# A change to a kernel

A Trainium2 kernel in raw Bass. Each change is traced through the code before it is run; then its result is given, and at the end why.

## The inputs

From the reference program:

~~~python
D_MODEL = 1024
BATCH = 1
SEQ = 512
DEPTH = 1
MEM_LEN = 256
CONV_W = 512
CONV_WIDTH = 3
ATT_HEADS = 8
ATT_DH = 64
ATT_W = ATT_HEADS * ATT_DH
MOBA_BLOCK = 256
MOBA_TOPK = 3
Q_CHUNK = 16
MEM_HEADS = 4
MEM_DH = 128
MEM_W = MEM_HEADS * MEM_DH
NUM_BUCKETS = 32
MAX_EXACT = NUM_BUCKETS // 2
MAX_DISTANCE = 1024
D_FF = 2816
FFN_CONV_WIDTH = 3
N_BRANCHES = 3
RMS_EPS = 1e-6
NEG = -1e30
IN_SPLITS = [CONV_W, CONV_W, CONV_W, ATT_W, ATT_W, ATT_W, MEM_W, D_MODEL, D_MODEL, D_MODEL]
IN_COLS = sum(IN_SPLITS)
IN_OFFSETS = list(np.cumsum(IN_SPLITS)[:-1])
HG_HEADS = 4
HG_DK = 128
HG_DV = 128
HG_WIDTH = HG_HEADS * HG_DV
SA_HEADS = 4
SA_DH = 64
SA_WIDTH = SA_HEADS * SA_DH
MEM_DH_2 = 64
MEM_WIDTH = MEM_HEADS * MEM_DH_2
MIX_WIDTH = HG_WIDTH + SA_WIDTH + MEM_WIDTH
IDX_HEADS = 8
IDX_DH = 64
TOPK_MAX = 256
N_MEM = 256
D_FF_2 = -(-8 * D_MODEL // (3 * 256)) * 256
CHUNK = 64
Q_BLOCK = 128
EPS = 1e-6
IN_WIDTH = sum(IN_SIZES)
f32 = jnp.float32
def setup_inputs(seed=0):
    out = dict(first_inputs(seed))
    for name, value in second_inputs(seed + 1).items():
        if name != "x":
            out[name + "_2"] = value
    return out
def setup_inputs(seed=0):
    import zlib
    import numpy as np
    out = dict(_drawn_inputs(seed))
    spreads = {}
    factors = {'g_mem': 7.573,
     'b_gate': 8.0,
     'ffn_conv_b': 5.857,
     'norm_mix_2': 6.531,
     'norm_mem_2': 41.967,
     'norm_ffn_2': 16.492,
     'hg_out_gain_2': 21.643,
     'sa_q_gain_2': 141.559,
     'sa_k_gain_2': 97.483,
     'mem_q_gain_2': 37.76,
     'mem_k_gain_2': 46.289}
    for name, (base, spread) in spreads.items():
        noise = np.random.default_rng([zlib.crc32(name.encode()), seed]).standard_normal(out[name].shape)
        drawn = base * np.exp(spread * noise) if base else spread * noise
        out[name] = __import__('jax').numpy.asarray(drawn.astype(out[name].dtype))
    for name, factor in factors.items():
        out[name] = (out[name] * factor).astype(out[name].dtype)
    return out
~~~

## The kernel

This version passes the check below. Parts that the changes do not touch are left out, as marked.

~~~python
import math
from contextlib import ExitStack
import numpy as np
import concourse.bass as bass
from concourse import mybir
F32 = mybir.dt.float32
F32R = mybir.dt.float32r
U8 = mybir.dt.uint8
ACT = mybir.ActivationFunctionType
ALU = mybir.AluOpType
AX = mybir.AxisListType
P = 128
D = 1024
KT = D // P
S = 512
TT = S // P
M = 256
MT = M // P
SLOT = 2048
COLS = SLOT // KT
DFF = 2816
FT = DFF // P
HEADS, DH = 8, 64
MHEADS, MDH = 4, 128
NB, NB_EXACT, NB_DIST = 32, 16, 1024
HG, HDK = 4, 128
SAH = 4
IDXH = 8
# ... lines 29 to 33 left out
VEC = {}
# ... lines 35 to 47 left out
FIRST = {}
_at = 0
for _name, _n in LOADS:
    FIRST[_name] = _at
# ... lines 52 to 66 left out
LEVEL_LOADS = ("sq", "sk", "mq", "sv")
# ... lines 68 to 82 left out
IW_SCALE = IDXH ** -0.5 * 64 ** -0.5
# ... lines 84 to 94 left out
class Slot:
    def __init__(self, bank, before, ready, load, per=0, ready_per=0):
        self.bank, self.before, self.ready, self.load = bank, before, ready, load
        self.per, self.ready_per = per, ready_per
def plan_banks():
    used, told = [0] * 8, [0] * 8
    slot = {}
    def use(key, bank, load=None):
        if load is None:
            told[bank] += 1
        slot[key] = Slot(bank, used[bank], told[bank] if load is None else load + 1, load)
        used[bank] += 1
    def tiles(name, n, banks=(0, 1, 2, 3), first=None, per=1):
        for t in range(n):
            last = first is not None and t % per == per - 1
            use((name, t), banks[t % len(banks)], first + t // per if last else None)
    def together(name, first):
        for t in range(4):
            use((name, t), (4, 5, 2, 3)[t], {1: first, 3: first + 1}.get(t))
    def loop(name, banks, times, ends, loads):
        own = [b for c, b in enumerate(banks) if c not in ends]
        for c, b in enumerate(banks):
            if c in ends:
                slot[name, c] = Slot(b, used[b] + banks[:c].count(b), ends[c] + 1, ends[c], banks.count(b), loads)
            else:
                earlier = [x for e, x in enumerate(banks[:c]) if e not in ends].count(b)
                slot[name, c] = Slot(b, used[b] + banks[:c].count(b), told[b] + earlier + 1, None, banks.count(b),
# ... lines 122 to 126 left out
    def norm(k):
        use(("sum", k), 7)
        use(("spread", k), 7)
    def attention(kind, n):
        for s in range(n):
            w = UNIT0[kind] + s
            if kind == "mem_2":
                use(("S", w), S_BANKS_2[(s // 2 if s < SAH * TT else s + 1) % 3])
            else:
                use(("S", w), S_BANKS[s % 4] if kind == "mem" else S_BANKS[s % 3])
            use(("T", w), T_BANK)
            use(("O", w), O_BANK_2 if kind == "att" and s // 2 % 2 else O_BANK)
    tiles("mem_k", 4, first=0, per=2)
    tiles("mem_v", 4, (4, 5, 2, 3), first=2, per=2)
    use(("spread", "mem"), 6)
    tiles("qm", 4, first=FIRST["qm"], per=2)
    use(("spread", "x"), 6)
    tiles("bias", 2, (4, 5))
    attention("mem", MHEADS * TT)
    tiles("v", 8, (2, 3), first=FIRST["v"], per=4)
    tiles("turn_mem", 4)
    tiles("q", 4, first=FIRST["q"], per=2)
    tiles("k", 4, first=FIRST["k"], per=2)
    attention("att", HEADS * TT)
    tiles("cc", 4, (2, 3), first=FIRST["cc"], per=2)
    tiles("cv", 4, (2, 3), first=FIRST["cv"], per=2)
    tiles("cb", 4, (2, 3), first=FIRST["cb"], per=2)
    tiles("turn_att", 4)
    loop("branch", [0, 1, 2, 3, 4, 5, 6, 7] * 2, 3,
         {c: FIRST["branch"] + m for m, c in enumerate((1, 3, 7, 9, 11, 15))}, 6)
    tiles("w_out", KT, first=FIRST["w_out"], per=2)
    norm("mix")
    use(("mem_k2", 0), 6, FIRST["mem_k2"])
    together("up_first", FIRST["up"])
    norm("ffn")
    tiles("up_second", 4, first=FIRST["up"] + 2, per=2)
    loop("up", [0, 1, 2, 3], FT // 2 - 2, {1: FIRST["up"] + 4, 3: FIRST["up"] + 5}, 2)
    loop("down", [0, 1, 2, 3], 2, {1: FIRST["down"] + 2, 3: FIRST["down"] + 5}, 6)
    norm("down")
# ... lines 166 to 175 stand in the diff
    tiles("hq", 4, first=FIRST["hq"], per=2)
    for t in range(16):
        use((LEVEL_LOADS[t // 4], t % 4), t % 3, FIRST["sq"] + t // 4 if t % 4 == 3 else None)
    for name in TURNS.values():
        tiles(name, 2, (3,))
    tiles("self", HG, (4, 5, 6, 7))
    for lv in range(LEVELS):
        tiles(("level", lv), 2, (4 + 2 * (lv % 2), 5 + 2 * (lv % 2)))
    attention("mem_2", 2 * SAH * TT)
    tiles("hi", 8, (2, 3), first=FIRST["hi"], per=4)
    tiles("hg", 8, (2, 3), first=FIRST["hg"], per=4)
    tiles("turn_kd", TT - 1, (TAIL_BANK,))
    tiles("state", TT - 1, (TAIL_BANK,))
    tiles("o_hg", TT, (TAIL_BANK,))
    tiles("turn_mix", KT)
    tiles("w_out_2", KT, (4, 5, 0, 1), first=FIRST["w_out_2"], per=2)
# ... lines 192 to 195 left out
    return slot
class Chain:
    def __init__(self, engine, sem):
        self.engine, self.sem, self.n, self.add = engine, sem, 0, 0
# ... lines 200 to 209 left out
def build(nc, A, out):
    slot = plan_banks()
    ctx = ExitStack()
    with ctx:
# ... lines 214 to 218 left out
        h_hi = at("h_hi", 16 * K, [KT, S], F32R)
        h_lo = at("h_lo", 32 * K, [KT, S], F32R)
# ... lines 221 to 230 left out
        ident = at("ident", small + 2816, [P])
        ones = at("ones", small + 3328, [P])
        st = at("st", small + 3840, [6, 16])
# ... lines 234 to 236 left out
        rms = at("rms", AR + 96 * K, [S])
# ... lines 238 to 277 left out
        g_tok = [at("g_tok0", AR + 64 * K, [TT, COLS]), at("g_tok1", AR + 26 * K, [TT, COLS])]
# ... lines 279 to 285 left out
        iw = at("iw", AR + 31 * K + 512, [TT, IDXH])
# ... lines 287 to 289 left out
        ik = [at(f"ik{s}", AR + (40 + 2 * s) * K, [S]) for s in range(2)]
        relu = [at(f"relu{s}", AR + (44 + 2 * s) * K, [S]) for s in range(2)]
        iwT = at("iwT", AR + 16 * K, [S])
# ... lines 293 to 307 left out
        th = [at(f"th{s}", AR + (24 + s) * K, [COLS]) for s in range(2)]
# ... lines 309 to 315 left out
        bank = [ctx.enter_context(nc.psum_tensor(f"bank{b}", [P, 512], F32)) for b in range(8)]
        def sem(name):
            return ctx.enter_context(nc.semaphore(name))
# ... lines 319 to 323 left out
        bank_free = [sem(f"bank_free{b}") for b in range(8)]
# ... lines 325 to 348 left out
        act_gate = sem("act_gate")
        prod = sem("prod")
        a_up = sem("a_up")
        a_down = sem("a_down")
        relu_used = sem("relu_used")
        heads_sq = sem("heads_sq")
        heads_ms = sem("heads_ms")
        heads_norm = sem("heads_norm")
        log_in, log_ready, log_used = sem("log_in"), sem("log_ready"), sem("log_used")
        hq_ready = sem("hq_ready")
        rms_col = sem("rms_col")
        up_ready, low_ready, z_ready, prefix_ready = sem("up_ready"), sem("low_ready"), sem("z_ready"), sem("prefix_ready")
        suffix_ready, kk_ready = sem("suffix_ready"), sem("kk_ready")
# ... lines 362 to 367 stand in the diff
        def vcol(name, j):
            return vec[:, VEC[name] + j:VEC[name] + j + 1]
        def turn(key, i=None):
            return slot[key].before if i is None else slot[key].before + slot[key].per * i
        def completion(key, i=None):
            s_ = slot[key]
            value = s_.ready if i is None else s_.ready + s_.ready_per * i
            return (bank_ready[s_.bank] if s_.load is None else w_used), value
        def scores(w):
            unit, _, _, keys = UNITS[w]
            return slice(w % 2 * M, (w % 2 + 1) * M) if unit == "mem_2" else slice(0, keys)
        def values(w, width):
            return slice(w % 2 * width, (w % 2 + 1) * width) if w >= UNIT0["att"] else slice(0, width)
        def B(key):
            return bank[slot[key].bank]
        @block.sync
        def _(sp):
# ... lines 385 to 408 left out
            def lead_piece(c):
                piece = slice(PIECES[c], PIECES[c + 1])
                sp.dma_start(lead[:, piece, :, :], A["lead"][:, piece, :, :]).then_inc(lead_in[c], 16)
            def x_half(c):
                half = slice(c * KT // 2, (c + 1) * KT // 2)
# ... lines 414 to 420 left out
            sp.dma_start(ident[:, :], A["ident"]).then_inc(const_in, 16)
# ... lines 422 to 431 left out
            sp.wait_ge(bank_free[slot["bias", 1].bank], turn(("bias", 1)) + 1)
# ... lines 433 to 446 left out
            stream(FIRST["down"] + 2, FIRST["idx"] + 1)
# ... lines 448 to 450 left out
            stream(FIRST["idx"] + 1, NLOADS)
            for j in range(KT):
                sp.wait_ge(bank_free[j % 4], turn(("down_2", j % 4), j // 4) + 1)
# ... lines 454 to 456 left out
        def _(pool):
# ... lines 458 to 461 left out
            pool.wait_ge(bank_free[O_BANK], turn(("O", UNIT0["att"] - 1)) + 1)
# ... lines 463 to 471 left out
            pool.wait_ge(bank_free[slot["spread", "x_2"].bank], turn(("spread", "x_2")) + 1)
# ... lines 473 to 478 left out
            pool.wait_ge(*completion(("turn_km", 1)))
# ... lines 480 to 485 left out
        def _(act):
            link = Chain(act, act_step)
            n = {"sq": 0, "heads": 0, "x": 0}
            def ready(key, i=None):
                act.wait_ge(*completion(key, i))
            def frees(key, ins):
                ins.then_inc(bank_free[slot[key].bank], 1)
            def round_w(m, i=None, per=0):
# ... lines 494 to 502 left out
                nc.scalar.activation(w_hi[PLACE[m]][:, :], raw[m % 2][:, :], ACT.Copy).then_inc(hi_ready, 1)
# ... lines 504 to 508 left out
            def root(width, sem_in, value):
                act.wait_ge(sem_in, value)
                nc.scalar.activation(st[:, 1, 0:width], st[:, 0, 0:width], ACT.Sqrt).then_inc(root_ready, 1)
            def norm_root(name, tokens):
                root(tokens // P, bank_free[7], turn(("sum", name)) + 1)
            def raised(hi, src, gain, j):
                nc.scalar.activation(hi, src, ACT.Copy, scale=vcol(gain, j)).then_inc(rounded, 1)
# ... lines 516 to 519 left out
            def tokens_out(name, dst, first=0, count=TT):
                for t in range(first, first + count):
                    ready((name, t))
                    frees((name, t), nc.scalar.activation(dst(t), B((name, t))[:, 0:COLS], ACT.Copy,
                                                          scale=st[:, 5, t % TT:t % TT + 1]))
            def turned(name, tiles, dst, scale=1.0):
                for j in tiles:
                    ready((name, j))
                    nc.scalar.activation(dst(j), B((name, j))[:, :], ACT.Copy, scale=scale).then_inc(rounded, 1)
            def attention(kind, count, between=None):
                rb, tb = (row, pT) if kind in ("mem", "att") else (row_2, pT_2)
                for s in range(count + LAG):
# ... lines 532 to 540 left out
                    if s < count:
# ... lines 542 to 552 left out
                        scale = MDH ** -0.5 if kind == "mem" else 1.0
                        if kind == "mem_2":
                            scale = q_root[:, int(unit == "mem_2"), 0, SAH * i + h:SAH * i + h + 1]
# ... lines 556 to 564 left out
            def wait_own(key):
                act.wait_ge(bank_free[slot[key].bank], turn(key) + 1)
# ... lines 567 to 569 left out
            for c in range(3):
                act.wait_ge(lead_in[c], 16)
                piece = slice(PIECES[c], PIECES[c + 1])
                nc.scalar.activation(w_hi[0][:, :].rearrange("p (k c) -> p k c", k=KT)[:, piece, :], lead[:, piece, 1, :],
                                     ACT.Copy).then_inc(hi_ready if c == 2 else hi_piece, 1)
# ... lines 575 to 597 left out
            act.wait_ge(rms_col, 1)
            for m in range(2):
                for t in (2 * m, 2 * m + 1):
                    ready(("mem_v", t))
                    frees(("mem_v", t), nc.scalar.activation(mv[:, t % 2, m * COLS:(m + 1) * COLS],
                                                             B(("mem_v", t))[:, 0:COLS], ACT.Copy,
                                                             scale=st[:, 5, 8 + t % 2:9 + t % 2]))
# ... lines 605 to 628 left out
            for t in range(4):
                wait_own(("cb", t))
                nc.scalar.activation(br_hi[:, t, :], cy[:, t, :], ACT.Copy).then_inc(rounded, 1)
            def merged_hi(j):
                act.wait_ge(merge_add, 4 + 16 + j + 1)
                nc.scalar.activation(br_hi[:, j, :], merged[:, j, :], ACT.Copy).then_inc(rounded, 1)
            def gates(i, last=False):
                for half in range(2):
                    for m in range(3):
                        round_w(FIRST["branch"] + 3 * half + m + 1, i, 6)
                        for t in range(2 * m, 2 * m + 2) if m < 2 else ():
                            c = 8 * half + t
                            act.wait_ge(bank_free[slot["branch", c].bank], turn(("branch", c), i) + 1)
# ... lines 642 to 652 left out
            for m in range(4):
# ... lines 654 to 656 left out
                for j in (2 * m, 2 * m + 1):
# ... lines 658 to 661 left out
                    frees(("w_out", j), nc.scalar.activation(mixed[:, j, :], B(("w_out", j))[:, :], ACT.Copy))
# ... lines 663 to 666 left out
            def next_input(gain, j):
                n["x"] += 1
                act.wait_ge(x_ready, n["x"])
                raised(h_hi[:, j, :], x[:, j, :], gain, j)
# ... lines 671 to 678 left out
            keep_rms("ffn", rms)
            def up_turn(name, it, i=None):
                for m in range(2):
# ... lines 682 to 685 left out
                    for c in (2 * m, 2 * m + 1):
                        key = (name, c)
                        act.wait_ge(bank_free[slot[key].bank], turn(key, i) + 1)
# ... lines 689 to 691 left out
                        nc.scalar.activation(y[c][:, :], tap[c % 2][:, :], ACT.Identity,
                                             bias=vec[:, bass.ds(j + VEC["ffn_conv_b"], 1)],
                                             scale=vec[:, bass.ds(j + (VEC["ffn_conv_w"] + 2 * 2 * FT), 1)]
# ... lines 695 to 699 left out
                for c in range(2):
                    act.wait_ge(prod, 2 * it + (c + 1))
                    nc.scalar.activation(a_hi[:, bass.ds(1024 * it + 512 * c, 512)], y[2 + c][:, :], ACT.Copy
# ... lines 703 to 708 left out
            for g in range(4):
# ... lines 710 to 718 left out
                for j in (2 * g, 2 * g + 1):
                    ready(("down", j % 4), j // 4)
                    squares(B(("down", j % 4))[:, :])
                    frees(("down", j % 4), nc.scalar.activation(down[:, j * S:(j + 1) * S], B(("down", j % 4))[:, :],
                                                                ACT.Copy))
            norm_root("down", S + M)
            round_w(FIRST["idx"])
            act.wait_ge(rms_col, 3)
            def memory_out(key, t, bank_cols, dst, last):
                ready(key)
                ins = nc.scalar.activation(dst[:, t, :], B(key)[:, bank_cols], ACT.Copy,
                                           scale=st[:, 5, 10 + t:11 + t])
                if last:
                    frees(key, ins)
            for t in range(MT):
                memory_out(("mem_k2", 0), t, slice(t * M, (t + 1) * M), km_tok, t == MT - 1)
            for j in range(2):
                next_input("norm_mix_2", j)
            for t in range(MT):
                memory_out(("mem_v2", t), t, slice(0, M), vm, True)
            for j in range(2, KT):
                next_input("norm_mix_2", j)
            wait_own(("mem_k2", 0))
            head_squares(km_tok[:, :, :], km_sq[:, :, :])
            head_root(MT * SAH)
# ... lines 744 to 757 stand in the diff
                    ready(("turn_km", f))
                    ins = nc.scalar.activation(kmT[odd][rows_, f, :], B(("turn_km", f))[rows_, 0:M], ACT.Copy,
# ... lines 760 to 765 stand in the diff
                    act.wait_ge(relu_used, w - 1)
                keys = P * (i + 1)
                frees(("idx", w), nc.scalar.activation(relu[w % 2][:, 0:keys], B(("idx", w))[:, 0:keys], ACT.Relu))
            def turned_heads(name, dst, gain):
                for f in range(2):
                    ready((name, f))
                    if name == "turn_sk":
                        nc.scalar.activation(dst[0][0:64, f, :], B((name, f))[0:64, :], ACT.Copy,
                                             scale=vcol(gain, 0)[0:64, :])
                        frees((name, f), nc.scalar.activation(dst[1][64:P, f, :], B((name, f))[64:P, :], ACT.Copy,
                                                              scale=vcol(gain, 0)[64:P, :]))
                        continue
                    frees((name, f), nc.scalar.activation(dst[:, f, :], B((name, f))[:, :], ACT.Copy,
                                                              scale=vcol(gain, 0)))
            round_w(FIRST["hf"] + 1)
            for m in range(2):
                round_w(FIRST["hf"] + m + 2)
                for t in (2 * m, 2 * m + 1):
                    wait_own(("hf", t))
# ... lines 785 to 787 left out
            link(nc.scalar.activation(abs_z[:, :], abs_z[:, :], ACT.Exp, scale=-1.0))
# ... lines 789 to 797 left out
            nc.scalar.activation(kk[:, :], sfx[:, :], ACT.Exp, scale=-1.0).then_inc(kk_ready, 1)
            for lv in range(LEVELS):
# ... lines 800 to 808 left out
                nc.scalar.activation(pairs(z[lv % 2])[:, :, 0, :], pairs(sfx)[:, :, 0, :], ACT.Exp, scale=-1.0
# ... lines 810 to 821 left out
                if lv == LEVELS - 1:
                    act.wait_ge(suffix_ready, LEVELS)
                    ready(("self", HG - 1))
                    nc.scalar.activation(kk[:, :], sfx[:, :], ACT.Exp, scale=-1.0).then_inc(decayed, 1)
# ... lines 826 to 831 left out
            def value_gate_tail(s):
                if s % 2 == 0 and 2 <= s <= 16:
                    if s == 2:
                        ready((("level", LEVELS - 1), 1))
                    tokens_out("hi", lambda t: v_hg[:, t % 4, t // 4 * COLS:(t // 4 + 1) * COLS], first=s // 2 - 1,
                               count=1)
                if s % 2 == 0 and 18 <= s <= 32:
# ... lines 839 to 842 left out
                    half_ = st[:, 5, 12 + t % TT:13 + t % TT]
                    nc.scalar.activation(g_tok[t // TT][:, t % TT, :],
                                         B(("hg", t))[:, 0:COLS], ACT.Copy, scale=half_)
                    if t >= 2:
                        act.wait_ge(gate_done, t - 1)
                    ins = nc.scalar.activation(th[t % 2][:, :], B(("hg", t))[:, 0:COLS], ACT.Tanh, scale=half_)
                    frees(("hg", t), ins)
# ... lines 850 to 854 left out
                if TAIL <= s < TAIL + 3:
                    c = s - TAIL
                    ready(("turn_kd", c))
                    frees(("turn_kd", c), nc.scalar.activation(kT[:, c, :, :], B(("turn_kd", c))[:, :]
                                                               .rearrange("p (h d) -> p h d", d=HDK), ACT.Copy))
                if TAIL + 6 <= s < TAIL + 10:
# ... lines 861 to 866 left out
                    frees(("o_hg", c), nc.scalar.activation(mix[:, c, MIX_HG:MIX_SA], B(("o_hg", c))[:, :], ACT.Copy))
# ... lines 868 to 884 left out
            def up_2_turn(name, i=None):
# ... lines 886 to 888 left out
                for c in range(2):
                    act.wait_ge(bank_free[slot[name, c].bank], turn((name, c), i) + 1)
# ... lines 891 to 905 left out
        def _(dve):
            link = Chain(dve, dve_step)
            n = {"sum": 0, "root": 0, "low": 0, "heads": 0}
            def ready(key, i=None):
                dve.wait_ge(*completion(key, i))
            def frees(key, ins):
                ins.then_inc(bank_free[slot[key].bank], 1)
            def wait_free(key, i=None):
                dve.wait_ge(bank_free[slot[key].bank], turn(key, i) + 1)
# ... lines 915 to 951 left out
            def norm_scale(name, tokens, keep=None, extra=0):
# ... lines 953 to 958 left out
                if extra:
                    nc.vector.tensor_copy(st[:, 5, 10:12], st[:, 2, tokens // P:width]).then_inc(rms_col, 1)
                if keep is not None:
# ... lines 962 to 965 left out
                    ins.then_inc(rms_col, 1)
                make_diag(tokens // P)
            def low_part(lo, src, hi, key=None):
# ... lines 969 to 971 left out
                if key is not None:
                    dve.wait_ge(split, n["low"])
                    dve.sem_inc(bank_free[slot[key].bank], 1)
# ... lines 975 to 1016 left out
            def attention(kind, count, bias_of, dst, between=None):
                rb = row if kind in ("mem", "att") else row_2
                for s in range(count + LAG + 1):
# ... lines 1020 to 1030 left out
                    elif s < count:
# ... lines 1032 to 1035 left out
                        scale = -1.0
                        if kind == "mem_2":
                            scale = q_root[:, 0, 1, SAH * i + h:SAH * i + h + 1]
                        if UNITS[w][0] == "mem":
                            link(nc.vector.reduce_max(mx[:, w % 8, 0:1], S_, AX.X))
                            scale = -MDH ** -0.5
# ... lines 1042 to 1050 left out
                    if s >= LAG + 1 and kind != "mem":
                        w = UNIT0[kind] + s - LAG - 1
                        if w % 2:
# ... lines 1054 to 1058 left out
                            nc.vector.tensor_tensor(
# ... lines 1060 to 1062 left out
                                ).then_inc(bank_free[slot["O", w].bank], 2)
# ... lines 1064 to 1077 left out
            def token_norm(tokens, first, keep):
# ... lines 1079 to 1084 left out
                nc.vector.tensor_copy(st[:, 5, keep:keep + count], st[:, 2, 0:count]).then_inc(rms_col, 1)
# ... lines 1086 to 1103 left out
            for j in range(KT):
# ... lines 1105 to 1107 left out
                if j in (4, 6):
                    for t in (2, 3) if j == 4 else (0, 1):
                        dve.wait_ge(bank_free[6], turn(("spread", "mem")) + 1)
# ... lines 1111 to 1175 left out
            def merges(i, last=False):
                for half in range(2):
# ... lines 1178 to 1186 left out
                    for t in range(4):
# ... lines 1188 to 1192 left out
                        dve.sem_inc(bank_free[4 + t], 1)
# ... lines 1194 to 1276 left out
            dve.wait_ge(bank_free[3], turn(("down", 3), 1) + 1)
# ... lines 1278 to 1281 left out
            split_w(FIRST["idx"])
            def head_norm(src, sq, tokens, keep=None):
# ... lines 1284 to 1286 left out
                heads = lambda a: a[:, :, :].rearrange("p t (h d) -> p (t h) d", d=64)
                link(nc.vector.tensor_reduce(st[:, 0, 0:width], heads(sq), AX.X, ALU.add))
                link(nc.vector.tensor_scalar(st[:, 0, 0:width], st[:, 0, 0:width], 1.0 / 64, EPS, ALU.mult, ALU.add))
                dve.sem_inc(heads_ms, 1)
                inverse_root(width)
                if keep is not None:
                    link(nc.vector.tensor_copy(q_root[:, keep, 0, :], st[:, 2, :]))
                    link(nc.vector.tensor_scalar(q_root[:, keep, 1, :], st[:, 2, :], -1.0, None, ALU.mult))
                    return
                nc.vector.tensor_tensor(heads(src), heads(src), st[:, 2, 0:width].unsqueeze(2)
                                        .to_broadcast([P, width, 64]), ALU.mult).then_inc(heads_norm, 1)
            head_norm(km_tok, km_sq, M)
            norm_scale("x_2", S, keep=0)
            split_w(FIRST["hf"])
# ... lines 1301 to 1312 stand in the diff
            dve.wait_ge(mask_in, 32)
            wait_free(("iw", 0))
            for w, (i, h) in enumerate(IDX):
                keys = P * (i + 1)
                wait_free(("idx", w))
                if w:
                    dve.wait_ge(relu_used, w)
                nc.vector.scalar_tensor_tensor(out=sel[:, i, 0:keys], in0=relu[w % 2][:, 0:keys],
                                               scalar=iw[:, i, h:h + 1], in1=sel[:, i, 0:keys], op0=ALU.mult,
                                               op1=ALU.add).then_inc(relu_used, 1)
            dve.wait_ge(relu_used, len(IDX))
            for i in range(1, TT):
                link(nc.vector.tensor_tensor(sel[:, i, P * i:P * (i + 1)], sel[:, i, P * i:P * (i + 1)], causal[:, :],
                                             ALU.add))
            def top_keys(first, last):
                for r in range(first, last):
                    i, step = 1 + r // (TOPK // 8), r % (TOPK // 8)
                    scores = sel[:, i, 0:P * (i + 1)]
                    link(nc.vector.max(st[:, 4, 0:8], scores))
                    link(nc.vector.match_replace(scores, in_to_replace=st[:, 4, 0:8], in_values=scores,
# ... lines 1333 to 1335 left out
            for m in range(2):
                if m == 0:
                    split_w(FIRST["hf"] + 1)
                for t in (2 * m, 2 * m + 1):
                    ready(("hf", t))
                    normal("hf", t, lf[:, t * S:(t + 1) * S])
                split_w(FIRST["hf"] + m + 2)
# ... lines 1343 to 1358 left out
            nc.vector.tensor_scalar(st[:, 5, 12:16], st[:, 5, 0:4], 0.5, None, ALU.mult).then_inc(half_rms, 1)
            def keep(h, lv, key):
                ready(key)
                frees(key, nc.vector.copy_predicated(
# ... lines 1363 to 1365 left out
            def keep_level(lv):
                l_, rows = 1 << lv, slice(0, LEVEL_ROWS[lv])
                for c in range(2):
# ... lines 1369 to 1375 left out
                    if lv == LEVELS - 1:
                        frees(key, nc.vector.tensor_copy(upper, made))
                        continue
                    frees(key, nc.vector.copy_predicated(
# ... lines 1380 to 1409 left out
            def value_gate_tail(s):
# ... lines 1411 to 1422 left out
                if TAIL + 3 <= s < TAIL + 6:
# ... lines 1424 to 1434 left out
                    dve.sem_inc(bank_free[slot["state", c].bank], 1)
# ... lines 1436 to 1471 left out
            for j in range(2, KT):
                if j < 6:
                    low_gained(mo_lo[:, j, :], B(("turn_mix", j))[:, :], "hg_out_gain", mo_hi[:, j, :], 0)
                    dve.wait_ge(split, n["low"])
                    dve.sem_inc(bank_free[slot["turn_mix", j].bank], 1)
# ... lines 1477 to 1527 left out
        def _(pe):
            n = {"diag": 0, "heads": 0}
            def claim(key, i=None):
                if slot[key].before or i is not None:
                    pe.wait_ge(bank_free[slot[key].bank], turn(key, i))
            def done(key, ins):
                ins.then_inc(completion(key)[0], 1)
            def weights(m, i=None, per=0):
                pe.wait_ge(lo_ready, m + 1 if i is None else m + 1 + per * i)
            def product(o, lh, ll, rh, rl, first, last):
                nc.tensor.matmul(o, lh, rh, start=first, stop=False)
                nc.tensor.matmul(o, lh, rl, start=False, stop=False)
                return nc.tensor.matmul(o, ll, rh, start=False, stop=last)
            def w(m, hi, ktiles=KT):
                return (w_hi if hi else w_lo)[PLACE[m]][:, :].rearrange("p (k c) -> p k c", k=ktiles)
            def feature_tile(o, m, c, ah, al, tokens=S, ktiles=KT, fresh=None, first=True, last=True, kk_=None,
                             inside=None):
                for kt in range(kk_ or ktiles):
                    if fresh is not None:
                        pe.wait_ge(split, fresh + kt + 1)
                    cs = slice(c * P, (c + 1) * P)
                    ins = product(o[:, 0:tokens], w(m, 1, ktiles)[:, kt, cs], w(m, 0, ktiles)[:, kt, cs], ah(kt),
                                  al(kt), first and kt == 0, last and kt == (kk_ or ktiles) - 1)
                    if inside is not None:
                        inside(kt)
                return ins
# ... lines 1554 to 1563 left out
            H = (lambda kt: h_hi[:, kt, :], lambda kt: h_lo[:, kt, :])
# ... lines 1565 to 1587 left out
            def together(name, first, fresh, norm_name, lag):
                for step in range(KT + lag):
                    for load in range(2):
# ... lines 1591 to 1598 left out
                        for c in range(2):
                            cs = slice(c * P, (c + 1) * P)
# ... lines 1601 to 1608 left out
            def spread_inside(name, at_kt):
                def inside(kt):
# ... lines 1611 to 1613 left out
            def sum_inside(at_kt, *args):
                def inside(kt):
# ... lines 1616 to 1629 left out
            def attention(kind, count, qk, vv, between=None):
                rb, tb = (row, pT) if kind in ("mem", "att") else (row_2, pT_2)
                for s in range(count + LAG + 1):
                    if LAG <= s < count + LAG and UNITS[UNIT0[kind] + s - LAG][0] in ("mem", "mem_2"):
                        u_ = UNIT0[kind] + s - LAG
                        pe.wait_ge(exp_ready, u_ + 1)
                        pe.sem_inc(bank_free[slot["S", u_].bank], 1)
# ... lines 1637 to 1663 left out
                    if s >= LAG + 1:
# ... lines 1665 to 1668 left out
                        pe.wait_ge(bank_free[slot["T", u_].bank], turn(("T", u_)) + 1)
# ... lines 1670 to 1682 left out
            def wait_all(name, keys):
                for key in keys:
                    pe.wait_ge(bank_free[slot[name, key].bank], turn((name, key)) + 1)
            for c in range(2):
                claim(("mem_k", c))
            for kt in range(KT):
# ... lines 1689 to 1693 left out
                for c in range(2):
                    cs = slice(c * P, (c + 1) * P)
# ... lines 1696 to 1729 left out
            def value_steps(s):
                for p_ in range(4 * s, 4 * s + 4) if s < MHEADS * TT else ():
                    t, kt = divmod(p_, KT)
                    ld, key, ts = FIRST["v"] + t // TT, ("v", t), slice(t % TT * P, (t % TT + 1) * P)
# ... lines 1734 to 1742 left out
            def all_read(kind, count):
                for w_ in range(UNIT0[kind] + count - 4, UNIT0[kind] + count):
                    pe.wait_ge(bank_free[slot["O", w_].bank], turn(("O", w_)) + 1)
# ... lines 1746 to 1754 left out
            def conv_steps(s):
                for p_ in range(KT * s // 3, KT * (s + 1) // 3):
                    tile, kt = divmod(p_, KT)
                    ld, key = FIRST["cc"] + tile // 2, (("cc", "cv", "cb")[tile // 4], tile % 4)
                    cs = slice(tile % 2 * P, (tile % 2 + 1) * P)
                    if kt == 0:
                        weights(ld)
                        claim(key)
                    ins = product(B(key)[:, :], w(ld, 1)[:, kt, cs], w(ld, 0)[:, kt, cs], h_hi[:, kt, :],
                                  h_lo[:, kt, :], kt == 0, kt == KT - 1)
# ... lines 1765 to 1771 left out
            def branches(i):
                for half in range(2):
                    for m in range(3):
                        ld = FIRST["branch"] + 3 * half + m
                        weights(ld, i, 6)
                        if m == 2:
                            pe.wait_ge(split, LOW_END["conv"])
                        for c in range(2 if m < 2 else 4):
                            key = ("branch", 8 * half + 2 * m + c)
                            claim(key, i)
                            if m < 2:
                                ins = feature_tile(B(key), ld, c, *H)
                            else:
                                ins = feature_tile(
                                    B(key), ld, c, lambda kt: branch(br_hi, i, kt), lambda kt: branch(br_lo, i, kt),
# ... lines 1787 to 1791 left out
            for m in range(4):
                weights(FIRST["w_out"] + m)
                for c in range(2):
                    key = ("w_out", 2 * m + c)
                    claim(key)
                    done(key, feature_tile(B(key), FIRST["w_out"] + m, c, lambda kt: br_hi[:, kt, :],
# ... lines 1798 to 1802 left out
            for t in range(MT):
                ins = token_tile(B(("mem_k2", 0))[:, t * M:(t + 1) * M], FIRST["mem_k2"], t, mn2_hi, mn2_lo,
                                 inside=spread_inside("mix", 4) if t else sum_inside(4, "mix", S))
            done(("mem_k2", 0), ins)
            together("up_first", FIRST["up"], LOW_END["mem_k2"], "ffn", 0)
            for m in range(2):
                weights(FIRST["up"] + 2 + m)
                for c in range(2):
                    key = ("up_second", 2 * m + c)
                    claim(key)
                    done(key, feature_tile(B(key), FIRST["up"] + 2 + m, c, *H,
                                           inside=spread_inside("ffn", 5) if m + c == 0 else None))
            def up(name, static):
                with pe.Fori(0, FT // 2 - static) as i:
                    for m in range(2):
                        ld = FIRST[name] + 2 * static + m
                        weights(ld, i, 2)
                        for c in range(2):
                            claim((name, 2 * m + c), i)
                            done((name, 2 * m + c), feature_tile(B((name, 2 * m + c)), ld, c, *H))
            def down_(name, hidden):
                with pe.Fori(0, 2) as i:
                    for g in range(2):
                        for c in range(2):
                            claim((name, 2 * g + c), i)
                        for m in range(3):
                            ld = FIRST[name] + 3 * g + m
                            weights(ld, i, 6)
                            pe.wait_ge(a_down, hidden + min(8 * m + 8, FT))
                            for c in range(2):
                                ins = feature_tile(
                                    B((name, 2 * g + c)), ld, c,
# ... lines 1835 to 1841 left out
            up("up", 2)
            down_("down", 2)
            pe.wait_ge(split, LOW_END["mem_2"])
            weights(FIRST["mem_v2"])
            for t in range(MT):
                key = ("mem_v2", t)
                claim(key)
                done(key, token_tile(B(key)[:, 0:COLS], FIRST["mem_v2"], t, mn2_hi, mn2_lo,
                                     inside=spread_inside("down", 4) if t else
                                     sum_inside(4, "down", S, (ssq, S), (ssq_mem, M))))
            together("iq", FIRST["iq"], LOW_END["mem_2"], "x_2", 0)
            def turn_heads(name, src, tokens):
                n["heads"] += 1
                pe.wait_ge(heads_norm, n["heads"])
# ... lines 1856 to 1884 stand in the diff
                                                   ik[h % 2][:, 0:P * (i + 1)], start=True, stop=True))
            for t in range(1, 4):
                ld = FIRST["hf"] + t // 2
                weights(ld)
                claim(("hf", t))
                done(("hf", t), feature_tile(B(("hf", t)), ld, t % 2, *H))
            feature_loads("hq", 2)
            def load_tokens(name, ld):
                weights(ld)
                for t in range(TT):
                    claim((name, t))
                    done((name, t), token_tile(B((name, t))[:, 0:COLS], ld, t, h_hi, h_lo))
            def chunk(a, h, c):
                return a[:, h * S + c * P:h * S + (c + 1) * P]
            def level_products(first, last):
                for p_ in range(first, last):
                    t, kt = divmod(p_, KT)
                    ld, key, ts = FIRST["sq"] + t // 4, (LEVEL_LOADS[t // 4], t % 4), slice(t % TT * P, (t % TT + 1) * P)
                    if p_ in TURNS or p_ - 3 in TURNS:
# ... lines 1904 to 1912 left out
                        for i in range(TT):
                            ins = nc.tensor.transpose(B((name, f))[:, i * P:(i + 1) * P], src[:, i, f * P:(f + 1) * P],
                                                      ident[:, :])
                        done((name, f), ins)
                    if kt == 0:
                        if t % 4 == 0:
                            weights(ld)
                        claim(key)
                    ins = product(B(key)[:, 0:COLS], h_hi[:, kt, ts], h_lo[:, kt, ts], w(ld, 1)[:, kt, :],
                                  w(ld, 0)[:, kt, :], kt == 0, kt == KT - 1)
# ... lines 1923 to 1951 left out
            def tail(k):
                if 0 <= k < 3:
# ... lines 1954 to 1957 left out
                    for h in range(HG):
                        ins = nc.tensor.transpose(B(("turn_kd", c))[:, h * P:(h + 1) * P], chunk(kk, h, c), ident[:, :])
                    done(("turn_kd", c), ins)
                elif 3 <= k < 6:
                    c = k - 3
                    claim(("state", c))
                    pe.wait_ge(bank_free[slot["turn_kd", c].bank], turn(("turn_kd", c)) + 1)
# ... lines 1965 to 1980 left out
            def mix_turn(j):
                claim(("turn_mix", j))
                for t in range(TT):
                    ins = nc.tensor.transpose(B(("turn_mix", j))[:, t * P:(t + 1) * P], mix[:, t, j * P:(j + 1) * P],
                                              ident[:, :])
                done(("turn_mix", j), ins)
            def value_gate_tail(s):
                for p_ in range(4 * s, 4 * s + 4) if s < 2 * SAH * TT else ():
                    t, kt = divmod(p_, KT)
                    ld, key, ts = FIRST["hi"] + t // TT, (("hi", "hg")[t // 8], t % 8), slice(t % TT * P, (t % TT + 1) * P)
                    if kt == 0:
                        weights(ld)
                        claim(key)
                    ins = product(B(key)[:, 0:COLS], h_hi[:, kt, ts], h_lo[:, kt, ts], w(ld, 1)[:, kt, :],
                                  w(ld, 0)[:, kt, :], kt == 0, kt == KT - 1)
# ... lines 1996 to 1998 left out
                if s in (2 * SAH * TT, 2 * SAH * TT + 1):
                    pe.wait_ge(bank_free[O_BANK], turn(("O", UNIT0["sa"] - 1)) + 1)
# ... lines 2001 to 2009 left out
            def out_product(c, kt):
                ld, key, cs = FIRST["w_out_2"], ("w_out_2", c), slice(c * P, (c + 1) * P)
                if kt == 0:
                    weights(ld)
                    claim(key)
                pe.wait_ge(split, LOW_END["x_2"] + kt + 1)
                ins = product(B(key)[:, :], w(ld, 1)[:, kt, cs], w(ld, 0)[:, kt, cs], mo_hi[:, kt, :], mo_lo[:, kt, :],
# ... lines 2017 to 2030 left out
            for m in range(1, 4):
                weights(FIRST["w_out_2"] + m)
                for c in range(2):
                    key = ("w_out_2", 2 * m + c)
                    claim(key)
                    done(key, feature_tile(B(key), FIRST["w_out_2"] + m, c, lambda kt: mo_hi[:, kt, :],
# ... lines 2037 to 2043 left out
def bucket_onehot():
    dist = np.arange(1024) - (S - 1)
    n = np.maximum(dist, NB_EXACT).astype(np.float32)
    large = NB_EXACT + (np.log(n / np.float32(NB_EXACT)) / np.float32(math.log(NB_DIST / NB_EXACT))
                        * np.float32(NB - NB_EXACT)).astype(np.int32)
    bucket = np.where(dist < NB_EXACT, dist, np.minimum(large, NB - 1))
    bucket = np.where(dist < 0, NB, bucket)
    return (bucket[None, :] == np.arange(NB + 1)[:, None]).astype(np.float32)
def level_masks():
    s, t = np.arange(P)[:, None], np.arange(P)[None, :]
    out = np.zeros((P, LEVELS + 1, P), np.uint8)
# ... lines 2055 to 2058 left out
def packed(w, cols=COLS, ktiles=KT):
    return w.reshape(ktiles, P, -1, cols).transpose(2, 1, 0, 3).reshape(-1, P, ktiles * cols)
def mixed_rows(w):
    hg, sa, mem = w[:HG * HDK], w[HG * HDK:HG * HDK + SAH * 64], w[HG * HDK + SAH * 64:]
    return np.concatenate([mem, hg, sa], 0)
def lay_out_weights(a):
    w_in, w_in2 = a["w_in"][0], a["w_in_2"][0]
    o = np.cumsum([0, 512, 512, 512, 512, 512, 512, 512, 1024, 1024, 1024])
    cb, cc, cv, q, k, v, qm, ga, gb, gc = (packed(w_in[:, o[j]:o[j + 1]]) for j in range(10))
    branches = []
    for g, w in ((ga, a["w_conv_out"]), (gb, a["w_attn_out"]), (gc, a["w_mem_out"])):
        w = packed(w[0], 512, 4)
        branches += [g[0:2], w[0:1], g[2:4], w[1:2]]
    def up(w):
        a_, g_ = packed(w[:, :DFF]), packed(w[:, DFF:])
        return np.stack([a_, g_], 1).reshape(2 * DFF // COLS, P, SLOT)
    def down(w):
        w = np.pad(w, ((0, 3 * 8 * P - DFF), (0, 0))).reshape(3, 8, P, 4, COLS)
# ... lines 2077 to 2083 stand in the diff
             packed(hq), packed(sq), packed(sk), packed(mq), packed(sv), packed(hi), packed(hg),
             packed(mixed_rows(a["w_out_2"][0])), up(a["w_ffn_in_2"][0]), down(a["w_ffn_out_2"][0])]
    return np.ascontiguousarray(np.concatenate(parts, 0))
def columns(a):
    col = lambda x: x.reshape(-1, P).T
    names = ["g_pre_mix", "g_post_mix", "g_pre_ffn", "g_post_ffn", "g_mem", "norm_mix_2", "norm_mem_2",
             "norm_ffn_2", "b_gate", "conv_mix_w", "ffn_conv_w", "ffn_conv_b"]
    heads = [np.tile(a[x + "_2"].reshape(-1), 2)[:, None] for x in ("sa_q_gain", "mem_q_gain", "sa_k_gain",
                                                                    "mem_k_gain")]
    heads.append(col(a["hg_out_gain_2"]))
    return np.ascontiguousarray(np.concatenate([col(a[x]) for x in names] + heads, 1))
def partition_rows(a):
    return np.ascontiguousarray(a.T.reshape(KT, P, -1).transpose(1, 0, 2))
def kernel(**inputs):
    import concourse.bacc as bacc
    from concourse.bass_utils import run_bass_kernel_spmd
    a = {name: np.asarray(value) for name, value in inputs.items()}
    weights = lay_out_weights(a)
    arrays = {
        "weights": weights,
        "xT": partition_rows(a["x"][0]),
        "lead": np.stack([partition_rows(a["mem"][0]), weights[0].reshape(P, KT, COLS)], 2),
# ... lines 2106 to 2110 left out
        "ident": np.eye(P, dtype=np.float32),
        "onehot": bucket_onehot(),
        "masks": level_masks(),
        "causal": np.where(np.arange(P)[None, :] <= np.arange(P)[:, None], 0, NEG).astype(np.float32),
# ... lines 2115 to 2122 left out
    return np.ascontiguousarray(r.results[0]["outT"].T)[None]
~~~

## The check

Each version is built for the chip and then run in the instruction-level simulator with its race detector on. The run must end, and the outputs must be finite and agree with the reference within bounds. A version can fail by a data race, a semaphore race, a deadlock, NaN or inf, wrong values, a read of memory that it has not written, or a refusal by the build. The simulator fills memory that was never written with NaN and refuses most reads of bytes that still belong to an earlier tile. The race detector takes semaphore waits and drains, with what follows from them, as order. Queue order serves between TensorE's matmuls and transposes, except in the row-tile case below; on another engine it does not order a compute instruction's write after an earlier compute instruction's read, whatever the distance. It also counts as data races, when nothing orders them, two engines on one PSUM bank and 32-partition quadrant, reads included; two matmuls from different row tiles of one tiling mode into one bank and quadrant; and two Pool instructions in which different Q7 cores both read or both write the same 16 partitions, the cores being counted from each operand's start partition. A wait on an engine's compute instruction covers its earlier compute instructions. Most reads of SBUF or PSUM bytes last written under another tensor's name are refused, padding included.

## Change 1, to the kernel above

~~~diff
--- before.py
+++ after.py
@@ -166,10 +166,9 @@
     tiles("mem_v2", 2, first=FIRST["mem_v2"], per=2)
     together("iq", FIRST["iq"])
     norm("x_2")
-    use(("iwT", 0), 1)
-    use(("ik", 0), 3, FIRST["idx"])
-    use(("iw", 0), 2)
-    tiles("turn_km", 2, (4, 5))
+    use(("ik", 0), 6, FIRST["idx"])
+    tiles("turn_km", 2, (1, 7))
+    use(("iw", 0), 1)
     for w in range(len(IDX)):
         use(("idx", w), 4 + w % 4)
     tiles("hf", 4, first=FIRST["hf"], per=2)
@@ -362,6 +361,7 @@
         decayed, state_ready = sem("decayed"), sem("state_ready")
         stored = sem("stored")
         padded = sem("padded")
+        iw_rows, ik_odd_in = sem("iw_rows"), sem("ik_odd_in")
         half_rms = sem("half_rms")
         gate_half, gate_done, hg_scaled = sem("gate_half"), sem("gate_done"), sem("hg_scaled")
         block = ctx.enter_context(nc.Block())
@@ -744,14 +744,10 @@
             norm_root("x_2", S)
             round_w(FIRST["hf"])
             keep_rms("x_2", rms)
-            ready(("iwT", 0))
-            frees(("iwT", 0), nc.scalar.activation(iwT[0:IDXH, :], B(("iwT", 0))[0:IDXH, :], ACT.Copy))
-            ready(("iw", 0))
-            act.wait_ge(rms_col, 4)
-            for t in range(TT):
-                ins = nc.scalar.activation(iw[:, t, :], B(("iw", 0))[:, t * IDXH:(t + 1) * IDXH], ACT.Copy,
-                                           scale=st[:, 5, 4 + t:5 + t])
-            frees(("iw", 0), ins)
+            ready(("ik", 0))
+            nc.scalar.activation(iwT[64:64 + IDXH, :], B(("ik", 0))[64:64 + IDXH, :], ACT.Copy).then_inc(iw_rows, 1)
+            wait_own(("ik", 0))
+            nc.scalar.dma_start(ik[1][64:P, :], ik[0][0:64, :]).then_inc(ik_odd_in, 16)
             for odd in range(2):
                 rows_ = slice(64 * odd, 64 * odd + 64)
                 for f in range(2):
@@ -760,6 +756,12 @@
                                                scale=vcol("mem_k_gain", 0)[rows_, :])
                     if odd:
                         frees(("turn_km", f), ins)
+            ready(("iw", 0))
+            act.wait_ge(rms_col, 4)
+            for t in range(TT):
+                ins = nc.scalar.activation(iw[:, t, :], B(("iw", 0))[:, t * IDXH:(t + 1) * IDXH], ACT.Copy,
+                                           scale=st[:, 5, 4 + t:5 + t])
+            frees(("iw", 0), ins)
             for w, (i, h) in enumerate(IDX):
                 ready(("idx", w))
                 if w >= 2:
@@ -1301,12 +1303,11 @@
             link(nc.vector.memset(ik[0][64:P, :], 0.0))
             link(nc.vector.memset(ik[1][0:64, :], 0.0))
             wait_free(("spread", "x_2"))
-            for t in (3, 0, 1, 2):
+            ready(("ik", 0))
+            frees(("ik", 0), nc.vector.tensor_tensor(ik[0][0:64, :], B(("ik", 0))[0:64, :], rms[0:64, :], ALU.mult))
+            for t in range(4):
                 ready(("iq", t))
                 normal("iq", t, iq[:, t, :])
-            ready(("ik", 0))
-            link(nc.vector.tensor_tensor(ik[0][0:64, :], B(("ik", 0))[0:64, :], rms[0:64, :], ALU.mult))
-            frees(("ik", 0), nc.vector.tensor_tensor(ik[1][64:P, :], B(("ik", 0))[64:P, :], rms[64:P, :], ALU.mult))
             link(nc.vector.tensor_scalar(vec[:, VEC["sa_q_gain"]:VEC["sa_q_gain"] + 2],
                                          vec[:, VEC["sa_q_gain"]:VEC["sa_q_gain"] + 2], 64 ** -0.5, None, ALU.mult))
             dve.wait_ge(set_up, 3)
@@ -1856,29 +1857,30 @@
                 turns(name, 2, lambda f, t: src[:, t, f * P:(f + 1) * P], tokens // P)
             ld = FIRST["idx"]
             weights(ld)
-            claim(("iwT", 0))
+            claim(("ik", 0))
             for kt in range(KT):
-                ins = product(B(("iwT", 0))[0:IDXH, :], w(ld, 1)[:, kt, P:P + IDXH], w(ld, 0)[:, kt, P:P + IDXH],
-                              h_hi[:, kt, :], h_lo[:, kt, :], kt == 0, kt == KT - 1)
+                cs = slice(0, 64 + IDXH)
+                ins = product(B(("ik", 0))[0:64 + IDXH, :], w(ld, 1)[:, kt, cs], w(ld, 0)[:, kt, cs], h_hi[:, kt, :],
+                              h_lo[:, kt, :], kt == 0, kt == KT - 1)
                 if kt == 4:
                     norm_spread("x_2")
-            done(("iwT", 0), ins)
+            done(("ik", 0), ins)
             def turn_iw(kt):
-                if kt == 6:
+                if kt == 3:
                     claim(("iw", 0))
-                    pe.wait_ge(bank_free[slot["iwT", 0].bank], turn(("iwT", 0)) + 1)
+                    pe.wait_ge(iw_rows, 1)
                     for t in range(TT):
                         ins = nc.tensor.transpose(B(("iw", 0))[:, t * IDXH:(t + 1) * IDXH],
-                                                  iwT[0:IDXH, t * P:(t + 1) * P], ident[0:IDXH, 0:IDXH])
+                                                  iwT[64:64 + IDXH, t * P:(t + 1) * P],
+                                                  ident[64:64 + IDXH, 64:64 + IDXH])
                     done(("iw", 0), ins)
-            claim(("ik", 0))
-            done(("ik", 0), feature_tile(B(("ik", 0)), ld, 0, *H, inside=turn_iw))
             turn_heads("turn_km", km_tok, M)
             weights(FIRST["hf"])
             claim(("hf", 0))
-            done(("hf", 0), feature_tile(B(("hf", 0)), FIRST["hf"], 0, *H))
+            done(("hf", 0), feature_tile(B(("hf", 0)), FIRST["hf"], 0, *H, inside=turn_iw))
             wait_all("iq", range(4))
             wait_all("ik", range(1))
+            pe.wait_ge(ik_odd_in, 16)
             for w_, (i, h) in enumerate(IDX):
                 claim(("idx", w_))
                 done(("idx", w_), nc.tensor.matmul(B(("idx", w_))[:, 0:P * (i + 1)], iq[:, h // 2, i * P:(i + 1) * P],
@@ -2077,7 +2079,7 @@
         return w.transpose(3, 0, 2, 1, 4).reshape(12, P, SLOT)
     o = np.cumsum([0, 512, 512, 512, 512, 256, 256, 256, 512, 64, 8, 256])
     hq, hf, hi, hg, sq, sk, sv, iq, ik, iw, mq = (w_in2[:, o[j]:o[j + 1]] for j in range(11))
-    idx = packed(np.pad(np.concatenate([ik, ik, iw], 1), ((0, 0), (0, COLS - 136))))
+    idx = packed(np.pad(np.concatenate([ik, iw], 1), ((0, 0), (0, COLS - 72))))
     kv2 = packed(a["w_mem_kv_2"][0])
     parts = [packed(a["w_mem_kv"][0]), qm, v, q, k, cc, cv, cb, *branches, packed(a["w_out"][0]), kv2[0:1],
              up(a["w_up"][0]), down(a["w_down"][0]), kv2[1:2], packed(iq), idx, packed(hf),
~~~

### Trace

1. Diff, in order.
 - plan_banks: the `iwT` slot goes; `ik` moves from bank 3 to 6; `turn_km` from banks 4, 5 to 1, 7; `iw` from bank 2 to 1 and after `turn_km`.
 - Two new semaphores, `iw_rows` and `ik_odd_in`.
 - ACT: copies rows 64:72 of the `ik` bank into `iwT`, then issues a DMA of `ik[0][0:64]` to `ik[1][64:P]`.
 - ACT: the `iw` scaling moves after the `turn_km` copies.
 - DVE: only `ik[0]` is computed, now before the four `iq` tiles, which run 0 to 3.
 - PE: one 72-column product replaces two; `turn_iw` moves to kt 3 of `hf` 0; a wait on `ik_odd_in` is added.
 - Weights: `[ik, iw]` padded by COLS - 72.

2. Weights. `np.concatenate([ik, iw], 1)` gives 64 + 8 = 72 columns, and 184 of padding makes 256 = COLS. The product takes `cs = slice(0, 64 + IDXH)`, columns 0:72, so PSUM rows 0:64 hold ik and 64:72 hold iw. Output `[72, 512]` fp32 is 2048 bytes per partition, one bank. The shapes agree.

3. Do the bank counts follow issue order? Bank 1: `mem_v2` 1, then `turn_km` 0, `iw`, `hf` 1. PE issues mem_v2, turn_heads, `turn_iw` inside hf 0, then hf 1: the same order. Bank 7: sum and spread of x_2, `turn_km` 1, `idx` 3. PE issues norm_spread at kt 4 of the `ik` product, before turn_heads. Bank 6: `mem_k2`, `ik`, `idx` 2. Bank 4: `iq` 0 then `idx` 0; bank 5: `iq` 1 then `idx` 1. Bank 2 and bank 3 now pass from `iq` straight to later users such as `hf` 2 and 3. Every removed slot loses its free and its turn together, since all turns come from plan_banks.

4. Ready counts. `ik` has load FIRST["idx"], so `done` increments `w_used` once, as the former `ik` tile did; the stream's count is kept. `iwT`'s increment of bank_ready[1] disappears together with its `told` entry. `turn_km` 0 and `iw` are non-load uses of bank 1, told in the order PE finishes them. The Pool's `completion(("turn_km", 1))` follows the slot to bank_ready[7], after the sum and spread increments.

5. Can the engines wait in a circle? ACT: `keep_rms`, `ready(ik)`, copy with `iw_rows`, `wait_own(ik)`, DMA, `turn_km`, `iw`. DVE frees `ik` after `wait_free(("spread", "x_2"))` and `ready(ik)`; neither needs ACT beyond `keep_rms`. PE reaches turn_heads needing heads_norm, which DVE issues in `head_norm` before this section, and the spread freed. `hf` 0 needs lo_ready for FIRST["hf"]: `split_w(FIRST["hf"])` is before the DVE's `ready(ik)`, and ACT's `round_w(FIRST["hf"])` is before its `ready(ik)`. At kt 3, `claim(iw)` needs `turn_km` 0 freed; ACT frees both turn_km tiles before `ready(iw)`. No circle.

6. Do ACT and DVE collide in bank 6? After the product, ACT reads rows 64:72, quadrant 2, while DVE reads rows 0:64, quadrants 0 and 1. The Trainium skill's PSUM page says accesses to different quadrants of one bank may coincide. No conflict.

7. DVE's free of `ik` says nothing of ACT's read of rows 64:72. Could `idx` 2 overwrite bank 6 under that read? PE runs `pe.wait_ge(iw_rows, 1)` at kt 3 of hf 0, before any `idx` claim, and `iw_rows` fires on that copy's completion. Ordered.

8. The DMA. Source `ik[0][0:64, :]` is written by the DVE instruction that `frees` the bank; ACT runs `wait_own(("ik", 0))` before issuing. Destination rows 64:128 of `ik[1]` are written by nothing else; the memset covers `ik[1][0:64]`. Old users of that region: the wait on the DVE free covers DVE's earlier instructions, with the waits behind them, and that DVE instruction waited on PE's `ik` product, which follows `iq`. PE waits `ik_odd_in` 16 before the first idx matmul; the full 16 means all data landed. `nc.scalar.dma_start` is a plain HWDGE copy of SBUF to SBUF with dim 0 as the partition. Zero halves plus data make all 128 rows written.

9. The removed wait order on `rms`: DVE's `ik` multiply now precedes the iq tiles. It still follows `wait_free(spread x_2)`, which formerly guarded the first read of `rms` in `normal`. The bodies of `keep_rms` and `normal` are left out; the printed wait stands ahead of both uses.

10. `iwT[64:72]`. Writer: the ACT copy, all 512 columns, same name. Reader: the transposes after `iw_rows`. `ident[64:72, 64:72]` is an 8 by 8 identity on the same partitions, and start partition 64 is a legal row position. Output `[128, 8]` at columns 8t in bank 1, four times from one row tile. Is there another writer of bank 1 in flight on a different row tile? `turn_km` 0 was read and freed before the claim; `hf` 1 claims after ACT frees `iw`. hf 0 accumulates in bank 0, so the transposes' clearing of bank 1's written-bits touches no open group.

11. Does the moved transpose outlive a wait that guarded `iwT`? Formerly `iw` was transposed before `turn_km`, so Pool's `turn_km` 1 wait covered it; now it comes later. The Pool's work after that wait is left out, and nothing printed places it on AR + 16 K. DVE's later writes come after `wait_free(("iw", 0))`, which follows the transposes.

12. `iw` consumer: DVE still runs `wait_free(("iw", 0))`, now bank_free[1] at turn + 1, after ACT's last scale. ACT's scales keep `rms_col` 4. `idx` matmuls read `iq` after `wait_all("iq", range(4))`. Scores stay the same: both parities hold the one ik.

13. Weighing: no fault follows from the printed lines. The riskiest new access is the DMA into `ik[1][64:P]`, closed by `wait_own(("ik", 0))` in front and `pe.wait_ge(ik_odd_in, 16)` behind. The remaining doubt is step 11's unseen Pool lines. The forecast is a pass.

Verdict before the run: it passes the check (chance of passing: 82 in 100).

### Result

The version passed the check. It also gave the right result on a Trainium2 chip.

## Why change 1 passed

A near version deadlocked:

~~~text
DeadlockException: Deadlock detected!
simulate(): machine quiescent with 40 timeline(s) still parked — deadlock:
  core 0 I-10718: parked on SemWait { wait: SyncWait { sync_type: semaphore, id: 103, ant_name: Some("lo_ready"), wait_mode: sem_ge_reg, wait_value: None, wait_reg: Some("SP_tmp_367") }, receive_overhead_ns: 0 }
  core 0 I-1428: parked on SemWait { wait: SyncWait { sync_type: semaphore, id: 112, ant_name: Some("bank_ready7"), wait_mode: sem_ge_imm, wait_value: Some(40), wait_reg: None }, receive_overhead_ns: 8 }
[cut]
~~~

From that version to this one:

~~~diff
--- before.py
+++ after.py
@@ -167,7 +167,7 @@
     together("iq", FIRST["iq"])
     norm("x_2")
-    use(("ik", 0), 3, FIRST["idx"])
-    use(("iw", 0), 2)
-    tiles("turn_km", 2, (4, 5))
+    use(("ik", 0), 6, FIRST["idx"])
+    tiles("turn_km", 2, (1, 7))
+    use(("iw", 0), 1)
     for w in range(len(IDX)):
         use(("idx", w), 4 + w % 4)
@@ -1306,5 +1306,5 @@
             ready(("ik", 0))
             frees(("ik", 0), nc.vector.tensor_tensor(ik[0][0:64, :], B(("ik", 0))[0:64, :], rms[0:64, :], ALU.mult))
-            for t in (3, 0, 1, 2):
+            for t in range(4):
                 ready(("iq", t))
                 normal("iq", t, iq[:, t, :])
~~~

The easiest break was the claim of `ik`. `together("iq", ...)` places `iq` 0 to 3 in banks 4, 5, 2 and 3. In the near version `use(("ik", 0), 3, FIRST["idx"])` put `ik` in bank 3, so PE's `claim(("ik", 0))` waited for DVE to free `iq` 3. DVE reaches `normal("iq", 3, ...)` only after `wait_free(("spread", "x_2"))` and `ready(("ik", 0))`. Both need PE past that claim: `norm_spread("x_2")` stands at kt 4 inside the `ik` product, and `done(("ik", 0), ins)` follows it. PE and DVE wait on each other.

The park on `bank_ready7` at 40 is likely the reader of that missing spread, and the SP park on `lo_ready` likely follows; the message names no engine for the first.

The near version's order (3, 0, 1, 2) could not help, since `ready(("ik", 0))` stands ahead of the loop. In the kernel before the change the spread ran inside the `iwT` product in bank 1, and `iq` 3 was normalised first, ahead of `ready(("ik", 0))`.

`use(("ik", 0), 6, FIRST["idx"])` breaks the circle: bank 6's previous user is `mem_k2`, freed by ACT in `memory_out` well before. The rule comes from the code: a claim must not need a free that stands behind the claimer's own product.

The trace in hindsight. The outcome was forecast, but the deciding wait was only half examined. Step 3 listed bank 6 as "`mem_k2`, `ik`, `idx` 2", which contains the protection. Step 5 asked about circles, yet tested `claim(iw)` and never asked whose free `claim(("ik", 0))` needs, nor used step 3's note that the spread DVE waits for is issued inside that product. None of them is false.

Steps 9 and 11 rested on left-out lines: the bodies of `keep_rms` and `normal`, and the Pool's work after its `turn_km` wait. Step 8 relied on an unseen layout for the former users of `ik[1]`. The pass settles these doubts for the simulator, and the right result on the chip agrees.

To carry over. When a product is merged or moved to another PSUM bank, find which earlier tile its claim waits for, and check that the engine freeing that tile is not already waiting for something issued inside or after that product.
